# Two-layer latent mixer with attention, S5, LRU and pooling branches

A Trainium2 kernel in Tile, and a series of changes to it. Each change is traced through the code, then its result is given.

The kernel runs two layers over 256 context and 1024 latent tokens, with the 1024 features on the partitions in 8 groups of 128 and the tokens in three column chunks `CH`. Before the first layer, `run` loads the input, computes modulation columns with `ada_first`, computes inverse norms with `stats`, and lets `build_h` store the modulated input as the F32R pair `Hh` and `Hl`. Each layer then runs its branches, merges them under gates, and projects the sum back in `out_proj`, while Python generators such as `s5` and `next_h` interleave their work with the matmul loops. The four PSUM pools take 2 + 3 + 2 + 1 = 8 tiles of one bank each. Dependences recorded on tile accesses order the engines, and a tile's slot is reused only after all accesses to the earlier tile.

## The inputs

The reference program's inputs, by name, type and shape:

~~~text
x: float32 [1, 1024, 1024]
c: float32 [1, 1024]
ctx: float32 [1, 256, 1024]
c_ctx: float32 [1024]
w_ada: float32 [2, 1024, 3072]
b_ada: float32 [2, 3072]
norm_g: float32 [2, 1024]
w_in: float32 [2, 1024, 6304]
mla_q_norm: float32 [2, 256]
mla_kv_norm: float32 [2, 128]
mla_w_uq: float32 [2, 256, 384]
mla_w_ukv: float32 [2, 128, 512]
mla_q_gain: float32 [2, 96]
mla_k_gain: float32 [2, 96]
s5_a_re: float32 [2, 2, 16, 64]
s5_a_im: float32 [2, 2, 16, 64]
s5_log_dt: float32 [2, 2, 16]
s5_b_re: float32 [2, 2, 16, 64, 16]
s5_b_im: float32 [2, 2, 16, 64, 16]
s5_c_re: float32 [2, 2, 16, 16, 64]
s5_c_im: float32 [2, 2, 16, 16, 64]
s5_d: float32 [2, 256]
s5_w_glu: float32 [2, 256, 256]
lru_conv_w: float32 [2, 4, 256]
lru_conv_b: float32 [2, 256]
lru_lambda: float32 [2, 2, 256]
lru_w_a: float32 [2, 2, 4, 64, 64]
lru_b_a: float32 [2, 2, 256]
lru_w_x: float32 [2, 2, 4, 64, 64]
lru_b_x: float32 [2, 2, 256]
pool_w: float32 [2, 4, 64, 64]
pool_b: float32 [2, 256]
pool_scale: float32 [2, 256]
w_branch: float32 [2, 4, 256, 1024]
w_out: float32 [2, 1024, 1024]
~~~

## The kernel

This version passes the check below. Parts that the changes do not touch are left out, as marked.

~~~python
import math
from contextlib import ExitStack
from itertools import chain
import numpy as np
import concourse.bass as bass
import concourse.tile as tile
from concourse import mybir
F32 = mybir.dt.float32
F32R = mybir.dt.float32r
I32 = mybir.dt.int32
AF = mybir.ActivationFunctionType
ALU = mybir.AluOpType
AX = mybir.AxisListType
PSUM = bass.MemoryType.PSUM
DRAM = bass.MemoryType.DRAM
D = 1024
NK = 8
NCTX = 256
NLAT = 1024
NT = NCTX + NLAT
DEPTH = 2
EPS = 1e-6
HEADS = 4
QSCALE = 96.0 ** -0.5
CH = [(0, 256), (256, 512), (768, 512)]
SC = 192
MLA, S5B, LRUB, POOLB = 0, 1, 2, 3
ORDER = [POOLB, LRUB, MLA, S5B]
BSCALE = {MLA: 0.25, S5B: 0.0625, LRUB: 0.25, POOLB: 0.25}
START = "x2 x1 a0 x0 q1 a1 q2 q0 a2 b01 p02 b00 b11 p12 p21 b10 b22 a3 b20 b31 p32 b30"
V_BADA, V_G, V_QN, V_KVN, V_QG, V_KG, V_KRG = 0, 24, 32, 34, 35, 37, 38
V_D, V_CW, V_CB, V_LAM, V_BA, V_BX, V_PB, V_PS = 39, 41, 49, 51, 55, 59, 63, 65
NV = 67
def view(ap, *dims):
    total = int(np.prod(dims))
    ap = ap[:, 0:total]
    if len(dims) == 1:
        return ap
    names = "abcd"[:len(dims)]
    return ap.rearrange(f"p ({' '.join(names)}) -> p {' '.join(names)}", **dict(zip(names, dims)))
def bc(ap, shape):
    return ap.to_broadcast(shape)
def col3(ap):
    return ap.rearrange("p (a b) -> p a b", b=1)
class Net:
    def __init__(self, nc, tc, I, out, ctx):
        self.nc, self.tc, self.I, self.out = nc, tc, I, out
        self.uid = 0
        pool = lambda name, bufs, **kw: ctx.enter_context(tc.tile_pool(name=name, bufs=bufs, **kw))
        self.pk = pool("keep", 1)
        self.wraw, self.whl = pool("wraw", 2), pool("whl", 4)
        self.stream, self.chain = pool("stream", 3), pool("chain", 2)
        self.psg, self.pss, self.psm, self.psp = (
            pool(n, b, space=PSUM) for n, b in (("psg", 2), ("pss", 3), ("psm", 2), ("psp", 1)))
        self.dp = pool("dram", 1, space=DRAM)
    def name(self, s):
        self.uid += 1
        return f"{s}{self.uid}"
    def phase(self, name):
        return self.tc.tile_pool(name=self.name(name), bufs=1, reuse_waits="tile")
    def t(self, pool, tag, n, bufs=None, dt=F32):
        kw = {} if bufs is None else {"bufs": bufs}
        return pool.tile([128, n], dt, tag=tag, name=self.name(tag), **kw)
    def st(self, n=512):
        return self.stream.tile([128, 512], F32, tag="st", name=self.name("st"))[:, 0:n]
    def sc(self, n=512):
        return self.chain.tile([128, 512], F32, tag="sc", name=self.name("sc"))[:, 0:n]
    def ps(self):
        return self.psm.tile([128, 512], F32, tag="m", name=self.name("pm"))
    def pg(self):
        return self.psg.tile([128, 512], F32, tag="g", name=self.name("pg"))
    def pS(self):
        return self.pss.tile([128, 512], F32, tag="s", name=self.name("pS"))
    def pP(self):
        return self.psp.tile([128, 512], F32, tag="p", name=self.name("pP"))
    def dram(self, shape, nm):
        return self.dp.tile(list(shape), F32, name=self.name(nm))
    def dma(self, out, in_):
        self.nc.sync.dma_start(out=out, in_=in_)
    def hp(self, off=6000):
        return self.tc.high_priority(offset=off)
    def tt(self, out, a, b, op, eng=None):
        (eng or self.nc.vector).tensor_tensor(out=out, in0=a, in1=b, op=op)
    def stt(self, out, a, s, b, op0, op1):
        self.nc.vector.scalar_tensor_tensor(out=out, in0=a, scalar=s, in1=b, op0=op0, op1=op1)
    def ts(self, out, a, s1, s2, op0, op1, eng=None):
        kw = {} if op1 is None else {"op1": op1}
        (eng or self.nc.vector).tensor_scalar(out=out, in0=a, scalar1=s1, scalar2=s2, op0=op0, **kw)
    def act(self, out, a, func, bias=None, scale=1.0, accum=None):
        kw = {}
        if bias is not None:
            kw["bias"] = bias
        if accum is not None:
            kw["accum_out"] = accum
        self.nc.scalar.activation(out=out, in_=a, func=func, scale=scale, **kw)
    def mm(self, out, lhsT, rhs, start=True, stop=True):
        self.nc.tensor.matmul(out=out, lhsT=lhsT, rhs=rhs, start=start, stop=stop)
    def tr(self, out, in_, ident):
        self.nc.tensor.transpose(out=out, in_=in_, identity=ident)
    def rsqrt(self, y, v, t):
        self.ts(y.bitcast(I32), v.bitcast(I32), -0.5, 1597463007.0, ALU.mult, ALU.add)
        for _ in range(3):
            self.tt(t, y, y, ALU.mult)
            self.stt(t, t, -0.5, v, ALU.mult, ALU.mult)
            self.stt(y, t, 1.5, y, ALU.add, ALU.mult)
    def split(self, hi, lo, src, eng=None):
        self.act(hi, src, AF.Copy)
        self.tt(lo, src, hi.bitcast(F32), ALU.subtract, eng)
    def gain_split(self, hi, lo, src, gain):
        self.act(hi, src, AF.Identity, scale=gain)
        self.stt(lo, src, gain, hi.bitcast(F32), ALU.mult, ALU.subtract)
    def load_w(self, src, nk, small=False):
        m = src.shape[1] // nk
        out = []
        with self.hp():
            for i in range(0, nk * m, 512):
                n = min(512, nk * m - i)
                raw = self.wraw.tile([128, 512], F32, tag="wr", name=self.name("wr"))
                th, tl, w, kw = ("wph", "wpl", 256, {"bufs": 2}) if small else ("wh", "wl", 512, {})
                hi = self.whl.tile([128, w], F32R, tag=th, name=self.name(th), **kw)
                lo = self.whl.tile([128, w], F32R, tag=tl, name=self.name(tl), **kw)
# ... lines 122 to 125 left out
    def gemm(self, ps, w, xh, xl):
        n, last = 0, len(w) * 3 - 1
        for k, (hi, lo) in enumerate(w):
            for a, b in ((lo, xh), (hi, xl), (hi, xh)):
                self.mm(ps, a, b(k), n == 0, n == last)
                n += 1
    def hgemm(self, w, ci, m=128, ps=None):
        s0, n = CH[ci]
        ps = self.pg() if ps is None else ps
        self.gemm(ps[0:m, 0:n], w, lambda k: self.Hh[:, k, s0:s0 + n], lambda k: self.Hl[:, k, s0:s0 + n])
        return ps[0:m, 0:n]
    def prologue(self):
# ... lines 138 to 167 left out
        ch = view(self.t(pk, "chl", 32, dt=F32R), 8, 4)
        self.split(ch[:, :, 0:2], ch[:, :, 2:4], view(cv, 8, 2))
        self.cact = ch
    def ada(self, l, c, bank):
        pt = bank()
        for k in range(NK):
            with self.hp():
                raw = self.wraw.tile([128, 512], F32, tag="wr", name=self.name("wa"))
                hi = self.whl.tile([128, 512], F32R, tag="wh", name=self.name("wah"))
                lo = self.whl.tile([128, 512], F32R, tag="wl", name=self.name("wal"))
                self.dma(raw, self.I["w_ada"][l, c, k])
                self.split(hi, lo, raw)
            for i, w in enumerate((lo, hi)):
                self.mm(pt[0:4], self.cact[:, k], w, k == 0 and i == 0, k == NK - 1 and i == 1)
            yield
        row = self.st()
        self.act(row[0:4], pt[0:4], AF.Copy)
        yield
        pq = bank()
        for i in range(4):
            self.tr(pq[:, 4 * i:4 * i + 4], row[0:4, 128 * i:128 * i + 128], self.ident[0:4, 0:4])
        self.ada_end(l, 4 * c, 4, pq)
        yield
    def ada_first(self, i, pool):
        for c in (i // 2, 2 + i // 2):
            cols = slice(256 * (i % 2), 256 * (i % 2) + 256)
            bank = self.pP()
            pt, pq = bank[0:4, 0:256], bank[:, 256:264]
            for k in range(0, NK, 2):
                raw, hi, lo = self.t(pool, "wa", 512, 8), self.t(pool, "wah", 512, 4, F32R), self.t(pool, "wal", 512, 4, F32R)
                self.dma(view(raw, 2, 256), self.I["w_ada"][0, c, k:k + 2].rearrange("k p n -> p k n")[:, :, cols])
                self.split(hi, lo, raw, self.nc.gpsimd if i > 0 and k < 4 else None)
                for d in range(2):
                    for w in (lo, hi):
                        self.mm(pt, self.cact[:, k + d], w[:, 256 * d:256 * d + 256], k + d == 0 and w is lo, k + d == NK - 1 and w is hi)
            row = self.st()
            self.act(row[0:4, 0:256], pt, AF.Copy)
            for t in range(2):
                self.tr(pq[:, 4 * t:4 * t + 4], row[0:4, 128 * t:128 * t + 128], self.ident[0:4, 0:4])
            self.ada_end(0, 4 * c + 2 * (i % 2), 2, pq)
    def ada_end(self, l, f, n, pq):
        col = lambda v: bc(col3(self.vec[l][:, v:v + n]), [128, n, 2])
        mo = self.mod[l][:, f:f + n]
        pq = view(pq, n, 4)
        self.stt(mo, pq[:, :, 0:2], 0.5, col(V_BADA + f), ALU.mult, ALU.add)
        self.stt(mo, pq[:, :, 2:4], 0.5, mo, ALU.mult, ALU.add)
        if 8 <= f < 16:
            self.stt(mo, mo, 1.0, col(V_G + f - 8), ALU.add, ALU.mult)
    def stats(self, ci, parts, pool, R):
        s0, n = CH[ci]
        nt = n // 128
        pt = self.ps()
        for t in range(nt):
            for i, p in enumerate(parts):
                self.mm(pt[:, t:t + 1], p[:, t * 128:(t + 1) * 128], self.ones, i == 0, i == len(parts) - 1)
        sm = self.t(pool, "nsm", 12, 3)
        v, y, w = sm[:, 0:nt], sm[:, 4:4 + nt], sm[:, 8:8 + nt]
        self.ts(v, pt[:, 0:nt], 1.0 / D, EPS, ALU.mult, ALU.add)
        self.rsqrt(y, v, w)
        yield
        rv = view(self.t(pool, "rv", 512), nt, 128)
        self.nc.vector.tensor_copy(out=rv, in_=bc(col3(y), [128, nt, 128]))
        pr = self.ps()
        for t in range(nt):
            self.tr(pr[:, t * 128:(t + 1) * 128], rv[:, t], self.ident)
        self.act(R[:, s0:s0 + n], pr[:, 0:n], AF.Copy)
        yield
    def build_h(self, l, ci, x, R, ks, pool=False):
        s0, n = CH[ci]
        who = 1 if ci == 0 else 0
        for k in ks:
            tmp = self.st(n)
            A = self.mod[l][:, 8 + k, who:who + 1]
            B = self.mod[l][:, k, who:who + 1]
            hi = self.Hh[:, k, s0:s0 + n]
            if pool:
                self.act(tmp, x[:, k], AF.Identity, scale=A)
                self.tt(tmp, tmp, R[:, s0:s0 + n], ALU.mult, self.nc.gpsimd)
            else:
                self.stt(tmp, x[:, k], A, R[:, s0:s0 + n], ALU.mult, ALU.mult)
            self.act(hi, tmp, AF.Identity, bias=B)
            self.stt(self.Hl[:, k, s0:s0 + n], tmp, B, hi.bitcast(F32), ALU.add, ALU.subtract)
    def tok_sums(self, out, parts, ones):
        pt = self.pP()
        nt = parts[0].shape[1] // 128
        c = ones.shape[1]
        for t in range(nt):
            for i, p in enumerate(parts):
                self.mm(pt[:, t * c:(t + 1) * c], p[:, t * 128:(t + 1) * 128], ones, i == 0, i == len(parts) - 1)
        src = pt[:, 0:nt * c]
        if c > 1:
            src = src.rearrange("p (a b) -> p a b", b=c)
        self.nc.vector.tensor_copy(out=out, in_=src)
    def mla_in(self, l, pa):
# ... lines 262 to 267 left out
        bank = iter([self.pg, self.pg, self.pS, self.pS, self.pS, self.ps])
        ws = [self.load_w(w, NK) for w in (I["w_in"][l, 0], I["w_kr"][l])]
        for part, ci in [(0, 1), (1, 1), (0, 0), (1, 0), (0, 2), (1, 2)] if l > 0 else [(p, ci) for p in range(2) for ci in (1, 2, 0)]:
            s0, n = CH[ci]
            cols = slice(s0, s0 + n)
            ps = self.hgemm(ws[part], ci, 64 if part else 128, next(bank)())
            sq = self.sc(n)
            with self.hp():
                if part == 0:
                    self.gain_split(ckv[:, 0, cols], ckv[:, 1, cols], ps, vec[:, V_KVN:V_KVN + 1])
                    self.act(sq, ps, AF.Square)
                else:
                    self.stt(m["krT"][0:64, cols], ps, vec[0:64, V_KRG:V_KRG + 1], m["rope"][0:64, cols], ALU.mult, ALU.mult)
                    self.act(sq[0:32], ps[0:32], AF.Square)
            rows = 32 if part else 128
            self.tok_sums(sv[:, part, s0 // 128:(s0 + n) // 128], [sq[0:rows]], self.ones[0:rows])
        return m
    def mla_kv(self, l, m, pa):
        nc, I, vec = self.nc, self.I, self.vec[l]
# ... lines 287 to 290 left out
        st = self.t(pa, "mst", 192)
        rkv, r2, tmp = st[:, 0:10], st[:, 10:20], st[:, 20:30]
        zk, rkh = (st[:, a:a + 40].rearrange("p (t h) -> p t h", h=4) for a in (32, 72))
        z2r = st[:, 112:192].rearrange("p (t h r) -> p t h r", h=4, r=2)
# ... lines 295 to 392 left out
    def attention(self, m, lat, oD, pt_):
        nc = self.nc
        scale = m["scale"]
        for h in range(HEADS):
# ... lines 397 to 405 left out
            for q0 in starts:
# ... lines 407 to 412 left out
                for b in range(2):
# ... lines 414 to 419 left out
                    for i, c0 in enumerate(cs):
                        n = min(512, nk - c0)
                        S = self.pS()[:, 0:n]
# ... lines 423 to 437 left out
                for kp in range(npair):
                    T = self.ps()
# ... lines 440 to 549 left out
    def pool(self, l, xps, oD, lat, pa, pr):
# ... lines 551 to 558 left out
        W = 1312
# ... lines 560 to 608 left out
    def cmul(self, o_re, o_im, a_re, a_im, b_re, b_im, t1, t2, eng=None):
        self.tt(t1, a_re, b_re, ALU.mult, eng)
        self.tt(t2, a_im, b_im, ALU.mult, eng)
        self.tt(o_re, t1, t2, ALU.subtract, eng)
        self.tt(t1, a_re, b_im, ALU.mult, eng)
        self.tt(t2, a_im, b_re, ALU.mult, eng)
        self.tt(o_im, t1, t2, ALU.add, eng)
    def s5_head(self, l, p5):
# ... lines 617 to 669 left out
        F_, B_ = slice(0, 64), slice(64, 128)
# ... lines 671 to 684 left out
        for (w_r, w_i), last in (((un[:, 0, :, 0:17], un[:, 1, :, 0:17]), 16), ((un[:, 0, :, 17:29], un[:, 1, :, 17:29]), 11)):
# ... lines 686 to 690 left out
            for k in (1, 2, 4, 8):
                c = min(k, last - k)
                q1, q2 = (tp[:, 128 * i:128 * i + 16 * c].rearrange("p (g t) -> p g t", t=c) for i in range(2))
                self.cmul(w_r[:, :, k + 1:k + 1 + c], w_i[:, :, k + 1:k + 1 + c], w_r[:, :, 1:c + 1], w_i[:, :, 1:c + 1],
                          bc(w_r[:, :, k:k + 1], [128, 16, c]), bc(w_i[:, :, k:k + 1], [128, 16, c]), q1, q2)
        return {"ao": ao, "un": un, "fr": fr, "fi": fi, "rho": rho}
    def s5(self, l, uF, uD, oD, lat, p5):
        nc, I = self.nc, self.I
        v, g = nc.vector, nc.gpsimd
        hd = self.s5_head(l, p5)
        ao, un = hd["ao"], hd["un"]
        yD = self.dram((16, 128, 160), "yD")
        F_, B_ = slice(0, 64), slice(64, 128)
        ctx_out = 0 in lat
        c0 = 0 if ctx_out else 32
        G = 2
        n = G * SC
        mats = I["s5p"][l][:, 48:1072].rearrange("p (k g i) -> p k g i", k=4, g=16)
        for q in range(16 // G):
# ... lines 710 to 713 left out
            self.dma(u, uD[gs].rearrange("g s i c -> (s i) g c"))
            bre, bim, cre, cim, bbr, bbi, nci = (cm[:, i] for i in (0, 1, 2, 3, 4, 5, 0))
            y12 = view(self.t(p5, "y12", 64), 2, G, 16)
            y1, y2 = y12[:, 0], y12[:, 1]
# ... lines 718 to 720 left out
            S4 = [128, G, 8, 16]
            e4 = lambda i: bc(ao[:, i, gs].rearrange("p g (t i) -> p g t i", i=1), S4)
            b4 = lambda a: bc(a.rearrange("p g (t i) -> p g t i", t=1), S4)
            rq = self.t(p5, "rqx", 1024)
            rqr, rqi = view(rq, 2, G, 16, 16)[:, 0], view(rq, 2, G, 16, 16)[:, 1]
            g.memset(rq, 0.0)
            tm = self.t(p5, "tm", 2 * n)
            m1, m2 = view(tm, 2, G, 8, 16)[:, 0], view(tm, 2, G, 8, 16)[:, 1]
            ev = view(self.t(p5, "er", 2 * n), 2, G, 8, 16)
            wb, wc, wk = (self.t(p5, n_, c) for n_, c in (("wb", 512), ("wc", 512), ("wk", 256)))
            wcv = view(wc, 2, G, 16, 8).rearrange("p k g i t -> p k g t i")
            for i, (x, y, z, w_, op, dst) in enumerate(((0, bbr, 1, bbi, ALU.subtract, rqr), (0, bbi, 1, bbr, ALU.add, rqi))):
                self.tt(m1, e4(x), b4(y), ALU.mult, g)
                self.tt(m2, e4(z), b4(w_), ALU.mult)
                self.tt(ev[:, i], m1, m2, op)
                self.act(dst[F_, :, 0:8], ev[F_, i], AF.Copy)
                self.act(dst[B_, :, 7:15], ev[B_, i], AF.Copy)
            self.tt(m1, e4(2), b4(cre), ALU.mult, g)
            self.tt(m2, e4(3), b4(cim), ALU.mult)
            self.tt(wcv[:, 0], m1, m2, ALU.subtract)
            self.tt(m1, e4(3), b4(cre), ALU.mult, g)
            self.tt(m2, e4(2), b4(nci), ALU.mult)
            self.tt(wcv[:, 1], m2, m1, ALU.subtract)
            pt = self.pS()
            for gg in range(G):
                for k in range(2):
                    self.tr(view(pt, G, 2, 128)[:, gg, k], ev[:, k, gg].rearrange("p t i -> p (t i)"), self.ident)
            self.act(wb, pt, AF.Copy)
            pt = self.pS()
            pv = view(pt, 2, G, 16)
            for gg in range(G):
                for w_ in range(2):
                    for i, (src, c_) in enumerate(((rqr, cre), (rqi, nci))):
                        self.mm(pv[:, w_, gg], src[:, gg, 8 * w_:8 * w_ + 8].rearrange("p t i -> p (t i)"), c_[:, gg], i == 0, i == 1)
            gt = self.t(p5, "y12", 64)
            self.act(gt, pt[:, 0:64], AF.Copy)
            gD = self.dram((256, 32), "s5g")
            self.dma(gD.rearrange("(w p) c -> p w c", w=2), view(gt, 2, 32))
            hk = view(self.t(p5, "yo", 320), 8, 32)
            rows = gD[0:240]
            self.dma(hk, bass.AP(tensor=rows.tensor, offset=rows.offset, ap=[[32, 128], [512, 8], [1, 32]]))
            self.act(view(wk, G, 16, 8).rearrange("p g i t -> p t g i"), hk.rearrange("p t (g i) -> p t g i", g=G), AF.Copy)
            ph = view(self.t(p5, "ph", 2 * n), 2, G, SC)
            dr, di = ph[:, 0], ph[:, 1]
            P4 = [128, G, 12, 16]
            wide = lambda x: x.rearrange("p g (m j) -> p g m j", j=16)
            fine = lambda i: bc(un[:, i, gs, 0:16].rearrange("p g (m j) -> p g m j", m=1), P4)
            coarse = lambda i: bc(un[:, i, gs, 17:29].rearrange("p g (m j) -> p g m j", j=1), P4)
            m1, m2 = view(tm, 2, G, 12, 16)[:, 0], view(tm, 2, G, 12, 16)[:, 1]
            self.tt(m1, coarse(0), fine(0), ALU.mult, g)
            self.tt(m2, coarse(1), fine(1), ALU.mult)
            self.tt(wide(dr), m1, m2, ALU.subtract)
            self.tt(m1, coarse(0), fine(1), ALU.mult, g)
            self.tt(m2, coarse(1), fine(0), ALU.mult)
            self.tt(wide(di), m1, m2, ALU.add)
            yield
            xt = self.t(p5, "rqx", 1024)[:, 0:2 * n]
            xv = view(xt, 2, G, SC)
            wbv, wkv = view(wb, G, 2, 128), view(wk, G, 128)
            for gg in range(G):
                ps = view(self.pS(), 2, SC)
                for k in range(2):
                    self.mm(ps[:, k], wbv[:, gg, k], u[:, gg])
                self.act(xv[:, :, gg], ps, AF.Copy)
            m1, m2 = view(tm, 2, G, SC)[:, 0], view(tm, 2, G, SC)[:, 1]
            rt = self.t(p5, "er", 2 * n)
            rv = view(rt, 2, G, SC)
            self.tt(m1, xv[:, 0], dr, ALU.mult)
            self.tt(m2, xv[:, 1], di, ALU.mult, g)
            self.tt(rv[:, 0], m1, m2, ALU.subtract)
            self.tt(m1, xv[:, 0], di, ALU.mult)
            self.tt(m2, xv[:, 1], dr, ALU.mult, g)
            self.tt(rv[:, 1], m1, m2, ALU.add)
            for k in range(2):
                for gg in range(G):
                    decay = bc(hd["rho"][:, G * q + gg:G * q + gg + 1], [128, SC])
                    a, b = rv[:, k, gg], xv[:, k, gg]
                    v.tensor_tensor_scan(out=b[F_], data0=decay[F_], data1=a[F_], initial=0.0, op0=ALU.mult, op1=ALU.add)
                    v.tensor_tensor_scan(out=b[B_][:, ::-1], data0=decay[B_], data1=a[B_][:, ::-1], initial=0.0,
                                         op0=ALU.mult, op1=ALU.add)
            for k, op in enumerate((ALU.add, ALU.subtract)):
                self.tt(m1, xv[:, k], dr, ALU.mult)
                self.tt(m2, xv[:, 1 - k], di, ALU.mult, g)
                self.tt(rv[F_, k, :, 1:160], m1[F_, :, 0:159], m2[F_, :, 0:159], op)
                self.tt(rv[B_, k, :, 32:160], m1[B_, :, 33:161], m2[B_, :, 33:161], op)
                if ctx_out:
                    g.memset(rv[F_, k, :, 0:1], 0.0)
                    self.tt(rv[B_, k, :, 0:31], m1[B_, :, 161:192], m2[B_, :, 161:192], op)
                    g.memset(rv[B_, k, :, 31:32], 0.0)
            for _ in range(3):
                yield
            yo = view(self.t(p5, "yo", 320), G, 160)
            wcm = view(wc, 2, G, 128)
            for gg in range(G):
                ps = self.pS()[:, c0:160]
                self.mm(ps, wkv[:, gg], u[:, gg, c0:160], True, False)
                self.mm(ps, wcm[:, 0, gg], rv[:, 0, gg, c0:160], False, False)
                self.mm(ps, wcm[:, 1, gg], rv[:, 1, gg, c0:160], False, True)
                self.act(yo[:, gg, c0:160], ps, AF.Copy)
            self.dma(yD[gs].rearrange("g p c -> p g c")[:, :, c0:160], yo[:, :, c0:160])
            yield
        yield from self.s5_out(l, uF, yD, oD, lat, p5)
    def s5_out(self, l, uF, yD, oD, lat, p5):
        vec = self.vec[l]
# ... lines 825 to 827 left out
        for ci in lat:
            s0, n = CH[ci]
            a0, cn = s0 // 8, n // 8
            gv = view(self.t(p5, "rqx", 1024), 2, n)
            for f in range(2):
                u, y, t = self.t(p5, "tm", 768), self.t(p5, "ph", 768), self.t(p5, "wb", 512)[:, 0:n]
                uv, yv = view(u, 8, cn), view(y, 8, cn)
                self.dma(uv, uF[f * 128:(f + 1) * 128, :, a0:a0 + cn])
                self.dma(yv, ys[f * 128:(f + 1) * 128, :, a0:a0 + cn])
                o = gv[:, f]
                self.stt(o.rearrange("p (c s) -> p s c", s=8), uv, vec[:, V_D + f:V_D + f + 1], yv[:, ::-1], ALU.mult, ALU.add)
                self.act(t, o, AF.Square)
                self.ts(t, t, 0.044715, 1.0, ALU.mult, ALU.add)
                self.tt(t, t, o, ALU.mult)
                self.act(t, t, AF.Tanh, scale=math.sqrt(2.0 / math.pi))
                self.stt(o, t, 1.0, o, ALU.add, ALU.mult)
            yield
            yield
            for f in range(2):
                ps = self.pS()[:, 0:n]
                for k in range(2):
                    self.mm(ps, wg[:, k, f * 128:(f + 1) * 128], gv[:, k], k == 0, k == 1)
                t = self.sc(n)
                self.act(t, ps, AF.Tanh, scale=0.25)
                self.stt(t, t, 1.0, gv[:, f], ALU.add, ALU.mult)
                self.dma(oD[f][:, s0:s0 + n], t)
    def gate(self, l, b, f, lat, gD):
        w = self.load_w(self.I["w_in"][l, 9 + 2 * b + f], NK)
        for ci in lat:
            s0, n = CH[ci]
            ps = self.hgemm(w, ci)
            t = self.st(n)
            with self.hp():
                self.act(t, ps, AF.Tanh, scale=0.5)
                self.stt(t, t, 1.0, ps, ALU.add, ALU.mult)
                self.dma(gD[f][:, s0:s0 + n], t)
    def logits(self, l, b, j, lat, tD, bg):
        w = self.load_w(self.I["w_in"][l, 17 + 8 * b + j], NK)
        for ci in lat:
            s0, n = CH[ci]
            ps = self.hgemm(w, ci)
            t = self.st(n)
            with self.hp():
                self.act(t, ps, AF.Tanh, scale=0.5)
                self.dma(tD[j][:, s0:s0 + n], t)
            next(bg, None)
    def merge(self, l, lat, oD, gD, tD, pc, s5):
# ... lines 875 to 879 left out
        for bi, b in enumerate(ORDER):
# ... lines 881 to 883 left out
            for ci in lat:
                s0, n = CH[ci]
                for f in range(2):
                    with self.hp(2000):
                        o, gt = (self.stream.tile([128, 512], F32, tag="og", name=self.name("og"), bufs=2)[:, 0:n] for _ in range(2))
# ... lines 889 to 892 left out
            for j in range(NK):
                if bi > 0:
                    w = self.load_w(I["w_in"][l, 17 + 8 * b + j], NK)
                else:
                    a0 = CH[lat[0]][0]
                    self.dma(y[j][:, a0:], tD[j][:, a0:])
                wp = self.load_w(I["w_branch"][l, b, j], 2, True)
                for ci in lat if j < NK - 1 else [1] + [c for c in lat if c != 1]:
                    s0, n = CH[ci]
                    if bi > 0:
                        ps = self.hgemm(w, ci)
                        t = self.st(n)
                        with self.hp():
                            self.act(t, ps, AF.Tanh, scale=0.5)
                    pp = self.ps()[:, 0:n]
                    self.gemm(pp, wp, lambda k: bh[:, k, s0:s0 + n], lambda k: bl[:, k, s0:s0 + n])
                    yj = y[j][:, s0:s0 + n]
                    with self.hp():
                        if bi == 0:
                            self.stt(yj, yj, 1.0, pp, ALU.add, ALU.mult)
                        else:
                            self.stt(t, t, 1.0, pp, ALU.add, ALU.mult)
                            self.tt(yj, yj, t, ALU.add, nc.gpsimd)
                    if bi > 0:
                        next(ada, None)
                        next(s5, None)
                    if b == S5B and ci == 2:
                        next(ada, None)
                        next(ada, None)
        for _ in ada:
            pass
        with self.hp():
            for ci in [1] + [c for c in lat if c != 1]:
                s0, n = CH[ci]
                for k in range(NK):
                    self.split(self.Hh[:, k, s0:s0 + n], self.Hl[:, k, s0:s0 + n], y[k][:, s0:s0 + n])
    def next_h(self, l, xs, acc, pd):
        R = self.t(pd, "R", NT)
        for cis in ((1, 0), (2,)):
            st = [self.stats(ci, [acc[ci]], pd, R) for ci in cis]
            for _ in range(2):
                for g in st:
                    next(g)
                yield
            for ci in cis:
                for k in range(0, NK, 4):
                    self.build_h(l, ci, xs[ci], R, range(k, k + 4))
                    yield
    def out_proj(self, l, groups, xsrc, pd, xs, acc, bg):
        last = l == DEPTH - 1
        for grp in groups:
            if not last:
                for ci in grp:
                    n = CH[ci][1]
                    xs[ci], acc[ci] = view(self.t(pd, f"x{ci}", 8 * n), 8, n), self.t(pd, f"acc{ci}", n)
            for j in range(NK):
                w = self.load_w(self.I["w_out"][l, j], NK)
                for ci in grp:
                    s0, n = CH[ci]
                    c = 1 if ci == 0 else 0
                    with self.hp(2000):
                        x0 = self.stream.tile([128, 512], F32, tag="og", name=self.name("ox"), bufs=2)[:, 0:n]
                        self.dma(x0, xsrc[:, j, s0:s0 + n])
                    ps = self.hgemm(w, ci)
                    x = x0 if last else xs[ci][:, j]
                    with self.hp():
                        self.stt(x, ps, self.mod[l][:, 16 + j, c:c + 1], x0, ALU.mult, ALU.add)
                        if last:
                            self.dma(self.out[:, j, s0 - NCTX:s0 - NCTX + n], x)
                        elif j == 0:
                            self.act(acc[ci], x, AF.Square)
                        else:
                            sq = self.sc(n)
                            self.act(sq, x, AF.Square)
                            self.tt(acc[ci], acc[ci], sq, ALU.add, self.nc.gpsimd)
                if grp is groups[-1] and 0 < j < NK - 1:
                    next(bg, None)
            if not last:
                for ci in grp:
                    s0, n = CH[ci]
                    if ci > 0:
                        self.dma(self.x1D[:, :, s0:s0 + n], xs[ci])
    def layer(self, l):
        tc = self.tc
# ... lines 977 to 979 left out
        with self.phase("pr") as pr, self.phase("pa") as pa:
# ... lines 981 to 988 left out
            gates = ((b, f) for b in ORDER for f in range(2))
            for _ in self.pool(l, xp, oD[POOLB], lat, pa, pr):
                b, f = next(gates)
                self.gate(l, b, f, lat, gD[b])
        with self.phase("p5") as p5:
            with self.phase("pt") as pt_:
                self.attention(m, lat, oD[MLA], pt_)
            for b, f in gates:
                self.gate(l, b, f, lat, gD[b])
            s5 = self.s5(l, uF, uD, oD[S5B], lat, p5)
            tD = self.dram((NK, 128, NT), "tD")
            for j in range(NK):
                self.logits(l, ORDER[0], j, lat, tD, s5)
            with self.phase("pc") as pc:
                self.merge(l, lat, oD, gD, tD, pc, s5)
    def run(self):
        I = self.I
        self.prologue()
        self.x1D = self.dram((128, 8, NT), "x1")
        pd_ = self.phase("pd")
        pd = pd_.__enter__()
        xs = {}
        with self.tc.tile_pool(name="wa", bufs=1, reuse_waits="tile") as wa:
            R = self.t(pd, "R", NT)
            for ci in (1, 2, 0):
                n = CH[ci][1]
                xs[ci] = view(self.t(pd, f"x{ci}", 8 * n), 8, n)
            for step in START.split():
                op, ci = step[0], int(step[-1])
                s0, n = CH[ci % 3]
                if op == "x":
                    for k in (0, 4):
                        self.dma(xs[ci][:, k:k + 4], I["xT"][:, k:k + 4, s0:s0 + n])
                elif op == "a":
                    self.ada_first(ci, wa)
                elif op == "q":
                    a = self.t(pd, "acc", 512, 2)[:, 0:n]
                    for k in range(NK):
                        sq = a if k == 0 else self.t(pd, "sq", 512, 2)[:, 0:n]
                        self.act(sq, xs[ci][:, k], AF.Square)
                        if k > 0:
                            self.tt(a, a, sq, ALU.add)
                    for _ in self.stats(ci, [a], pd, R):
                        pass
                else:
                    k = 2 * int(step[1])
                    self.build_h(0, ci, xs[ci], R, (k, k + 1), op == "p")
        for l in range(DEPTH):
            if l > 0:
                for _ in h:
                    pass
            pd_.__exit__(None, None, None)
            self.layer(l)
            pd_ = self.phase("pd")
            pd = pd_.__enter__()
            if l < DEPTH - 1:
                xs, acc = {}, {}
                h = self.next_h(l + 1, xs, acc, pd)
                self.out_proj(l, [[1, 0], [2]], I["xT"] if l == 0 else self.x1D, pd, xs, acc, h)
            else:
                self.out_proj(l, [[1], [2]], I["xT"] if l == 0 else self.x1D, pd, {}, {}, iter(()))
        pd_.__exit__(None, None, None)
def mixer_kernel(nc, tc, I, out):
    with ExitStack() as ctx:
        Net(nc, tc, I, out, ctx).run()
def _rope_table():
# ... lines 1055 to 1057 left out
    col = (t % 64).astype(np.float32)[:, None] * inv
    out = np.ones((64, NT), np.float32)
    out[32:64, :NCTX] = 0.0
    for i, ang in ((0, row), (16, col)):
# ... lines 1062 to 1065 left out
        out[40 + i:48 + i, NCTX:] = s
    return np.concatenate([out, out], 0)
_PARTNER = np.array([i + 8 if i % 16 < 8 else i - 8 for i in range(32)])
def _edge_table():
    out = np.zeros((128, 66), np.float32)
    e = out[:, :64].reshape(128, 2, 4, 8)
    for f in range(2):
        for half in range(2):
            w = (2, 4, 8, 16)[2 * f + half]
            rows = slice(64 * half, 64 * half + 64)
            out[rows, 64 + f] = 1.0 / w
            for si, n in enumerate((NCTX, NLAT)):
                t = np.arange(n)
                cnt = np.clip(t + w // 2, 0, n) - np.clip(t - w // 2, 0, n)
                e[rows, f, 2 * si] = 1.0 / cnt[:8]
                e[rows, f, 2 * si + 1] = 1.0 / cnt[-8:]
    return out
def _kt(w):
    k, m = w.shape
    return w.reshape(k // 128, 128, m).transpose(1, 0, 2).reshape(128, -1)
def _cols(w):
    k, m = w.shape
    return w.reshape(k // 128, 128, m // 128, 128).transpose(2, 1, 0, 3).reshape(m // 128, 128, k)
def _fv(v):
    return v.reshape(-1, 128).T
def _blockdiag(w):
    out = np.zeros((128, 128), np.float32)
    out[:64, :64] = w[0]
    out[64:, 64:] = w[1]
    return out
def _layout(a):
    L = {}
# ... lines 1098 to 1151 left out
def kernel(**inputs):
    import concourse.bacc as bacc
    from concourse.bass_utils import run_bass_kernel_spmd
    arrays = _layout({k: np.asarray(v) for k, v in inputs.items()})
    nc = bacc.Bacc("TRN2", target_bir_lowering=False, num_devices=1)
    I = {k: nc.dram_tensor(f"in_{k}", v.shape, mybir.dt.from_np(v.dtype), kind="ExternalInput").ap() for k, v in arrays.items()}
    out = nc.dram_tensor("out_y", (128, 8, NLAT), F32, kind="ExternalOutput").ap()
    with tile.TileContext(nc) as tc:
        mixer_kernel(nc, tc, I, out)
    r = run_bass_kernel_spmd(nc, [{f"in_{k}": v for k, v in arrays.items()}], core_ids=[0])
    y = np.asarray(r.results[0]["out_y"])
    return np.ascontiguousarray(y.transpose(1, 0, 2).reshape(D, NLAT).T)[None]
~~~

## The check

Each version is built for the chip and then run in the instruction-level simulator with its race detector on. The run must end, and the outputs must be finite and agree with the reference within bounds. A version can fail by a data race (a PSUM bank conflict among them), a semaphore race, a deadlock, NaN or inf, wrong values, a read of memory that it has not written, or a refusal by the build. The simulator fills memory that was never written with NaN and refuses most reads of bytes that still belong to an earlier tile. Tile gives a tile its slot at its first write; tiles of one tag take their slots in the order in which the code first writes them, while other ready work may be reordered; a deadlock over slots is found when the kernel is built.

## Change 1, to the kernel above

~~~diff
--- before.py
+++ after.py
@@ -27,7 +27,6 @@
 MLA, S5B, LRUB, POOLB = 0, 1, 2, 3
 ORDER = [POOLB, LRUB, MLA, S5B]
 BSCALE = {MLA: 0.25, S5B: 0.0625, LRUB: 0.25, POOLB: 0.25}
-START = "x2 x1 a0 x0 q1 a1 q2 q0 a2 b01 p02 b00 b11 p12 p21 b10 b22 a3 b20 b31 p32 b30"
 V_BADA, V_G, V_QN, V_KVN, V_QG, V_KG, V_KRG = 0, 24, 32, 34, 35, 37, 38
 V_D, V_CW, V_CB, V_LAM, V_BA, V_BX, V_PB, V_PS = 39, 41, 49, 51, 55, 59, 63, 65
 NV = 67
@@ -232,7 +231,7 @@
             self.tr(pr[:, t * 128:(t + 1) * 128], rv[:, t], self.ident)
         self.act(R[:, s0:s0 + n], pr[:, 0:n], AF.Copy)
         yield
-    def build_h(self, l, ci, x, R, ks, pool=False):
+    def build_h(self, l, ci, x, R, ks):
         s0, n = CH[ci]
         who = 1 if ci == 0 else 0
         for k in ks:
@@ -240,11 +239,7 @@
             A = self.mod[l][:, 8 + k, who:who + 1]
             B = self.mod[l][:, k, who:who + 1]
             hi = self.Hh[:, k, s0:s0 + n]
-            if pool:
-                self.act(tmp, x[:, k], AF.Identity, scale=A)
-                self.tt(tmp, tmp, R[:, s0:s0 + n], ALU.mult, self.nc.gpsimd)
-            else:
-                self.stt(tmp, x[:, k], A, R[:, s0:s0 + n], ALU.mult, ALU.mult)
+            self.stt(tmp, x[:, k], A, R[:, s0:s0 + n], ALU.mult, ALU.mult)
             self.act(hi, tmp, AF.Identity, bias=B)
             self.stt(self.Hl[:, k, s0:s0 + n], tmp, B, hi.bitcast(F32), ALU.add, ALU.subtract)
     def tok_sums(self, out, parts, ones):
@@ -938,6 +933,7 @@
                 for k in range(0, NK, 4):
                     self.build_h(l, ci, xs[ci], R, range(k, k + 4))
                     yield
+            yield None
     def out_proj(self, l, groups, xsrc, pd, xs, acc, bg):
         last = l == DEPTH - 1
         for grp in groups:
@@ -1009,30 +1005,32 @@
         pd = pd_.__enter__()
         xs = {}
         with self.tc.tile_pool(name="wa", bufs=1, reuse_waits="tile") as wa:
+            self.ada_first(0, wa)
+            for ci in (1, 2, 0):
+                s0, n = CH[ci]
+                xs[ci] = view(self.t(pd, f"x{ci}", 8 * n), 8, n)
+                for k in (0, 4):
+                    self.dma(xs[ci][:, k:k + 4], I["xT"][:, k:k + 4, s0:s0 + n])
             R = self.t(pd, "R", NT)
             for ci in (1, 2, 0):
                 n = CH[ci][1]
-                xs[ci] = view(self.t(pd, f"x{ci}", 8 * n), 8, n)
-            for step in START.split():
-                op, ci = step[0], int(step[-1])
-                s0, n = CH[ci % 3]
-                if op == "x":
-                    for k in (0, 4):
-                        self.dma(xs[ci][:, k:k + 4], I["xT"][:, k:k + 4, s0:s0 + n])
-                elif op == "a":
+                a = self.t(pd, "acc", 512, 2)[:, 0:n]
+                for k in range(NK):
+                    sq = a if k == 0 else self.t(pd, "sq", 512, 2)[:, 0:n]
+                    self.act(sq, xs[ci][:, k], AF.Square)
+                    if k > 0:
+                        self.tt(a, a, sq, ALU.add)
+                for _ in self.stats(ci, [a], pd, R):
+                    pass
+                if ci:
                     self.ada_first(ci, wa)
-                elif op == "q":
-                    a = self.t(pd, "acc", 512, 2)[:, 0:n]
-                    for k in range(NK):
-                        sq = a if k == 0 else self.t(pd, "sq", 512, 2)[:, 0:n]
-                        self.act(sq, xs[ci][:, k], AF.Square)
-                        if k > 0:
-                            self.tt(a, a, sq, ALU.add)
-                    for _ in self.stats(ci, [a], pd, R):
-                        pass
-                else:
-                    k = 2 * int(step[1])
-                    self.build_h(0, ci, xs[ci], R, (k, k + 1), op == "p")
+            for ci in (1, 2, 0):
+                self.build_h(0, ci, xs[ci], R, (0, 1))
+            for i in range(1, 4):
+                if i > 2:
+                    self.ada_first(i, wa)
+                for ci in (1, 2, 0):
+                    self.build_h(0, ci, xs[ci], R, (2 * i, 2 * i + 1))
         for l in range(DEPTH):
             if l > 0:
                 for _ in h:
~~~

The START schedule and build_h's GpSimd branch are replaced by fixed loops of loads, stats, ada_first and build_h, and next_h gains one more yield per group. Two things are to be checked: whether every build_h(0, ...) follows the ada_first call that writes the self.mod[0] columns it reads, and whether out_proj's next(bg) calls leave next_h short of stats for chunk 2 until acc[2] is complete.

`ada_first(i)` takes c from `(i // 2, 2 + i // 2)` and calls `self.ada_end(0, 4 * c + 2 * (i % 2), 2, pq)`, so call i writes columns 2i, 2i + 1, 8 + 2i and 9 + 2i of `self.mod[0]`. `build_h` reads columns k and 8 + k for k = 2i and 2i + 1. Call 0 stands first, calls 1 and 2 follow the stats of chunks 1 and 2 under `if ci:`, and call 3 stands before pair (6, 7). Every pair follows its own call, and `R` is filled for all chunks before the first `build_h`. The remaining `stt` forms the same product of x, A and R.

In `next_h` the group `(1, 0)` now pauses 2 + 4 + 1 = 7 times. `out_proj` calls `next(bg, None)` only in its last group and for j = 1 to 6, so six resumptions end after the second `build_h` of chunk 0. The stats on `acc[2]` come from `for _ in h:`, after `out_proj` has issued the add of j = 7. That loop exhausts the generator, so the added pauses lose no work.

Verdict: it passes the check.

Result: the version passed the check.

## Change 2, on top of change 1

~~~diff
--- before.py
+++ after.py
@@ -212,13 +212,13 @@
         self.stt(mo, pq[:, :, 2:4], 0.5, mo, ALU.mult, ALU.add)
         if 8 <= f < 16:
             self.stt(mo, mo, 1.0, col(V_G + f - 8), ALU.add, ALU.mult)
-    def stats(self, ci, parts, pool, R):
+    def stats(self, ci, parts, pool, R, np_=1):
         s0, n = CH[ci]
         nt = n // 128
         pt = self.ps()
-        for t in range(nt):
-            for i, p in enumerate(parts):
-                self.mm(pt[:, t:t + 1], p[:, t * 128:(t + 1) * 128], self.ones, i == 0, i == len(parts) - 1)
+        for i, p in enumerate(parts):
+            for t in range(nt):
+                self.mm(pt[:, t:t + 1], p[:, t * 128:(t + 1) * 128], self.ones, i == 0 and t == 0, i == np_ - 1 and t == nt - 1)
         sm = self.t(pool, "nsm", 12, 3)
         v, y, w = sm[:, 0:nt], sm[:, 4:4 + nt], sm[:, 8:8 + nt]
         self.ts(v, pt[:, 0:nt], 1.0 / D, EPS, ALU.mult, ALU.add)
@@ -231,6 +231,11 @@
             self.tr(pr[:, t * 128:(t + 1) * 128], rv[:, t], self.ident)
         self.act(R[:, s0:s0 + n], pr[:, 0:n], AF.Copy)
         yield
+    def square(self, x, pool):
+        n = x.shape[1]
+        sq = self.t(pool, "sq", 512, 2)[:, 0:n]
+        self.act(sq, x, AF.Square)
+        return sq
     def build_h(self, l, ci, x, R, ks):
         s0, n = CH[ci]
         who = 1 if ci == 0 else 0
@@ -1014,21 +1019,11 @@
             R = self.t(pd, "R", NT)
             for ci in (1, 2, 0):
                 n = CH[ci][1]
-                a = self.t(pd, "acc", 512, 2)[:, 0:n]
-                for k in range(NK):
-                    sq = a if k == 0 else self.t(pd, "sq", 512, 2)[:, 0:n]
-                    self.act(sq, xs[ci][:, k], AF.Square)
-                    if k > 0:
-                        self.tt(a, a, sq, ALU.add)
-                for _ in self.stats(ci, [a], pd, R):
+                for _ in self.stats(ci, (self.square(xs[ci][:, k], pd) for k in range(NK)), pd, R, NK):
                     pass
-                if ci:
-                    self.ada_first(ci, wa)
-            for ci in (1, 2, 0):
                 self.build_h(0, ci, xs[ci], R, (0, 1))
             for i in range(1, 4):
-                if i > 2:
-                    self.ada_first(i, wa)
+                self.ada_first(i, wa)
                 for ci in (1, 2, 0):
                     self.build_h(0, ci, xs[ci], R, (2 * i, 2 * i + 1))
         for l in range(DEPTH):
~~~

The startup squares now go one by one into stats, which sums them in PSUM under one start and one stop per bank, and the ada_first calls move. Two things are to be checked: whether columns of pt after the first are overwritten by part 0 and accumulated afterwards, and whether each sq tile is read by all its matmuls before its slot among two is rewritten.

`pt = self.ps()` holds 512 fp32 per partition, one bank, and each matmul writes one column on all 128 partitions. Its start flag is set only for `i == 0 and t == 0`. The Trainium skill's page "PSUM — Partial Sum Buffer" states that this flag clears the written bits of the whole bank on the quadrants written, and that a later matmul overwrites where the bit is clear and adds where it is set. Part 0 therefore overwrites columns 1 to nt - 1, and parts 1 to 7 add. The one stop is the last matmul, for `np_` = 8 at startup and 1 from `next_h`, and `self.ts(v, pt[:, 0:nt], ...)` follows it.

`enumerate(parts)` pulls one `square` per pass, so the 4 matmuls of part k (2 for chunk 0) are issued before square k + 1. Square k + 2 takes the slot of square k after those matmuls, and what they wait for (square k, `self.ones`, the slot of `pt` and the writes to it before them) all stands earlier in the code, so no circle forms.

For i = 1 to 3, `self.ada_first(i, wa)` now directly precedes pair (2i, 2i + 1), whose modulation columns it writes. Pair (0, 1) still follows call 0, and the `stats` call in front of it fills `R` for its chunk.

Verdict: it passes the check.

Result: the version passed the check.

## Change 3, to the kernel above

~~~diff
--- before.py
+++ after.py
@@ -735,10 +735,10 @@
                 self.tt(ev[:, i], m1, m2, op)
                 self.act(dst[F_, :, 0:8], ev[F_, i], AF.Copy)
                 self.act(dst[B_, :, 7:15], ev[B_, i], AF.Copy)
-            self.tt(m1, e4(2), b4(cre), ALU.mult, g)
+            self.tt(m1, e4(2), b4(cre), ALU.mult)
             self.tt(m2, e4(3), b4(cim), ALU.mult)
             self.tt(wcv[:, 0], m1, m2, ALU.subtract)
-            self.tt(m1, e4(3), b4(cre), ALU.mult, g)
+            self.tt(m1, e4(3), b4(cre), ALU.mult)
             self.tt(m2, e4(2), b4(nci), ALU.mult)
             self.tt(wcv[:, 1], m2, m1, ALU.subtract)
             pt = self.pS()
@@ -767,10 +767,10 @@
             fine = lambda i: bc(un[:, i, gs, 0:16].rearrange("p g (m j) -> p g m j", m=1), P4)
             coarse = lambda i: bc(un[:, i, gs, 17:29].rearrange("p g (m j) -> p g m j", j=1), P4)
             m1, m2 = view(tm, 2, G, 12, 16)[:, 0], view(tm, 2, G, 12, 16)[:, 1]
-            self.tt(m1, coarse(0), fine(0), ALU.mult, g)
+            self.tt(m1, coarse(0), fine(0), ALU.mult)
             self.tt(m2, coarse(1), fine(1), ALU.mult)
             self.tt(wide(dr), m1, m2, ALU.subtract)
-            self.tt(m1, coarse(0), fine(1), ALU.mult, g)
+            self.tt(m1, coarse(0), fine(1), ALU.mult)
             self.tt(m2, coarse(1), fine(0), ALU.mult)
             self.tt(wide(di), m1, m2, ALU.add)
             yield
~~~

In s5, the four products into m1 that feed wcv, dr and di move from GpSimd to Vector. Two things are to be checked: whether the G, 12, 16 views of tm are written only after the last reads through the overlapping G, 8, 16 views, and whether each second product into m1 waits for the subtract that reads the first.

`tm` has 2 * 384 = 768 columns. The `G, 8, 16` views put m1 in columns 0 to 255 and m2 in 256 to 511; the `G, 12, 16` views put them in 0 to 383 and 384 to 767. The last read through the first pair is `self.tt(wcv[:, 1], m2, m1, ALU.subtract)`. The first write through the second is `self.tt(m1, coarse(0), fine(0), ALU.mult)`, later in the code and on the same tile, so the recorded write-after-read keeps it behind that subtract.

`self.tt(wcv[:, 0], m1, m2, ALU.subtract)` reads m1 before `self.tt(m1, e4(3), b4(cre), ALU.mult)` rewrites it, and `wide(dr)` stands likewise before the product `coarse(0), fine(1)`. These are overlaps on one tile, tracked whichever engine issues them.

The three subtracts and the one add that read the moved products now each read two fresh Vector results. The Trainium skill's page "VectorE: DVE Perf Modes" says that the pipeline drain does not protect such a read and a semaphore does; the recorded read-after-write supplies that wait. All inputs of the moved products span 128 partitions, so they start in the same quadrant.

Verdict: it passes the check.

Result: the version passed the check.
